# A change to a kernel

A Trainium2 kernel in raw Bass for eight cores. Each change is traced through the code before it is run; then its result is given, and at the end why.

## The inputs

From the reference program:

~~~python
D_MODEL = 1024
BATCH = 32
SEQ = 256
DEPTH = 4
DEC_BATCH = 4
DEC_SEQ = 2048
PAST_LEN = 256
GRID_W = 64
N_MIXERS = 3
D_FF = 4 * D_MODEL
D_RNN = D_MODEL
LRU_BLOCK = 256
N_LRU_BLOCKS = D_RNN // LRU_BLOCK
LRU_CONV_W = 4
LRU_C = 8.0
CONF_CONV_W = 31
NA_HEAD_DIM = 64
NA_HEADS = D_MODEL // NA_HEAD_DIM
NA_WIN_ROWS = 8
NA_WIN_COLS = 16
Q_BLOCK = 128
ATT_SCALE = NA_HEAD_DIM ** -0.5
EPS = 1e-6
N_LRU_LAYERS = (DEPTH + 2) // 3
N_CONV_LAYERS = (DEPTH + 1) // 3
N_NA_LAYERS = DEPTH // 3
F32 = jnp.float32
def setup_inputs(seed: int = 0) -> dict:
    key = jax.random.key(seed)
    ks = iter(jax.random.split(key, 48))
    def nrm(shape, s):
        return jax.random.normal(next(ks), shape, F32) * s
    d = D_MODEL
    u = jax.random.uniform(next(ks), (N_LRU_LAYERS, 2, D_RNN), F32, 0.9, 0.999)
    a_base = u ** (1.0 / LRU_C)
    lru_lambda = jnp.log(a_base) - jnp.log1p(-a_base)
    return {
        'x_prompt': nrm((BATCH, SEQ, d), 1.0),
        'x_sample': nrm((DEC_BATCH, DEC_SEQ, d), 1.0),
        'state_lru': nrm((DEC_BATCH, N_LRU_LAYERS, 2, D_RNN), 0.5),
        'cache_k': nrm((DEC_BATCH, N_NA_LAYERS, PAST_LEN, NA_HEADS, NA_HEAD_DIM), 1.0),
        'cache_v': nrm((DEC_BATCH, N_NA_LAYERS, PAST_LEN, NA_HEADS, NA_HEAD_DIM), 1.0),
        'c': nrm((DEC_BATCH, d), 1.0),
        'c_ctx': nrm((d,), 1.0),
        'w_mod': nrm((DEPTH, d, 6 * d), 0.5 * d ** -0.5),
        'b_mod': nrm((DEPTH, 6 * d), 0.02),
        'w_ff1': nrm((DEPTH, d, D_FF), d ** -0.5),
        'w_ff2': nrm((DEPTH, D_FF, d), D_FF ** -0.5),
        'lru_w_in': nrm((N_LRU_LAYERS, d, 2 * D_RNN), d ** -0.5),
        'lru_conv_w': nrm((N_LRU_LAYERS, LRU_CONV_W, D_RNN), LRU_CONV_W ** -0.5),
        'lru_conv_b': nrm((N_LRU_LAYERS, D_RNN), 0.02),
        'lru_w_a': nrm((N_LRU_LAYERS, 2, N_LRU_BLOCKS, LRU_BLOCK, LRU_BLOCK), LRU_BLOCK ** -0.5),
        'lru_b_a': nrm((N_LRU_LAYERS, 2, D_RNN), 0.02),
        'lru_w_x': nrm((N_LRU_LAYERS, 2, N_LRU_BLOCKS, LRU_BLOCK, LRU_BLOCK), LRU_BLOCK ** -0.5),
        'lru_b_x': nrm((N_LRU_LAYERS, 2, D_RNN), 0.02),
        'lru_lambda': lru_lambda,
        'lru_w_out': nrm((N_LRU_LAYERS, D_RNN, d), D_RNN ** -0.5),
        'conf_w_pw1': nrm((N_CONV_LAYERS, d, 2 * d), d ** -0.5),
        'conf_b_pw1': nrm((N_CONV_LAYERS, 2 * d), 0.02),
        'conf_dw_w': nrm((N_CONV_LAYERS, CONF_CONV_W, d), CONF_CONV_W ** -0.5),
        'conf_dw_b': nrm((N_CONV_LAYERS, d), 0.02),
        'conf_ln_g': 1.0 + nrm((N_CONV_LAYERS, d), 0.02),
        'conf_ln_b': nrm((N_CONV_LAYERS, d), 0.02),
        'conf_w_pw2': nrm((N_CONV_LAYERS, d, d), d ** -0.5),
        'conf_b_pw2': nrm((N_CONV_LAYERS, d), 0.02),
        'na_w_qkv': nrm((N_NA_LAYERS, d, 3 * d), d ** -0.5),
        'na_w_o': nrm((N_NA_LAYERS, d, d), d ** -0.5),
        'na_rpb': nrm((N_NA_LAYERS, NA_HEADS, 2 * NA_WIN_ROWS - 1, 2 * NA_WIN_COLS - 1), 0.1),
        'final_g': 1.0 + nrm((d,), 0.02),
    }
~~~

## The kernel

This version passes the check below. Parts that the changes do not touch are left out, as marked.

~~~python
import numpy as np
from contextlib import ExitStack
import concourse.bass as bass
import concourse.mybir as mybir
from concourse.bass_utils import run_bass_kernel_spmd
F32 = mybir.dt.float32
BF16 = mybir.dt.bfloat16
ALU = mybir.AluOpType
AF = mybir.ActivationFunctionType
T = 2048
D = 1024
NCH = 8
TB = 512
NTB = 4
# ... lines 15 to 19 left out
def _smalls_layout():
    off = {}
    cur = 0
    def add(name, n):
        nonlocal cur
        off[name] = (cur, n)
# ... lines 26 to 57 left out
class Waits:
    def __init__(self, engine):
        self.engine = engine
        self.held = {}
    def wait_ge(self, sem, value):
        if value > self.held.get(sem.name, 0):
            self.engine.wait_ge(sem, value)
            self.held[sem.name] = value
# ... lines 66 to 70 left out
def att_banks():
    groups = []
    for g in range(4):
# ... lines 74 to 81 left out
        for js in local:
            bank, off = [], 0
            for j in js:
                qs = []
                for i in range(4 * g, 4 * g + 4):
                    lo, hi = max(0, i - 2), min(15, i + 2)
                    if i < 2:
                        lo, hi = 0, 3
                    elif i > 13:
                        lo, hi = 12, 15
# ... lines 92 to 120 left out
    return ADDS[s + 1]
def weight_tiles():
    tiles = []
    for l in range(LAYERS):
# ... lines 125 to 131 stand in the diff
        else:
            tiles += [('qkv', 0, c) for c in range(NCH)]
            tiles += [('wo', 0, hf) for hf in range(2)]
        for g in range(NG):
            tiles += [('ff1', l, 2 * g), ('ff1', l, 2 * g + 1), ('ff2', l, 2 * g), ('ff2', l, 2 * g + 1)]
    return tiles
TILES = weight_tiles()
TILE_AT = {t: n for n, t in enumerate(TILES)}
# ... lines 140 to 145 left out
def build_program():
# ... lines 147 to 153 left out
    w_mod = din('w_mod', [4, D, 6 * D])
# ... lines 155 to 175 left out
    with es:
# ... lines 177 to 186 left out
        cch = sb('cch', [128, 2, 32], F32)
        gb2 = sb('gb2', [128, 8], F32)
        hbias = sb('hbias', [128, 64], F32)
        wm3 = sb('wm3', [128, 64], F32)
        quart = sb('quart', [128, 1], F32)
        scr = sb('scr', [128, 18496], F32)
        ps = es.enter_context(nc.psum_tensor('ps', [128, 8, 512], F32))
        def sem(name):
            return es.enter_context(nc.semaphore(name))
# ... lines 196 to 202 stand in the diff
        s_ldo = sem('ld_o')
        s_sty = [sem('st_y%d' % i) for i in range(4)]
        s_ones, s_scb, s_cexp, s_cch = sem('ones'), sem('scb'), sem('cexp'), sem('cch')
        s_modmm, s_mod = sem('modmm'), sem('mod')
        s_sq, s_stat, s_ln, s_rstd = sem('sq'), sem('stat'), sem('ln'), sem('rstd')
        s_tmp, s_ha, s_hv = sem('tmp'), sem('h_act'), sem('h_dve')
        s_f1, s_relu, s_hid, s_f2, s_fres = sem('f1'), sem('relu'), sem('hid'), sem('f2'), sem('fres')
        s_lrec, s_ltap, s_lcv, s_lg, s_lt = sem('lrec'), sem('ltap'), sem('lcv'), sem('lg'), sem('lt')
        s_lx, s_lb, s_lsc, s_lgm, s_lge = sem('lx'), sem('lb'), sem('lsc'), sem('lgm'), sem('lge')
        s_ly, s_lst, s_lo, s_lres = sem('ly'), sem('lst'), sem('lo'), sem('lres')
        s_stx, s_rla = sem('st_x'), sem('reload_a')
        s_rl = [sem('reload%d' % i) for i in range(4)]
        s_pw1, s_sg, s_zp, s_tw, s_dw, s_yev = sem('pw1'), sem('sg'), sem('zp'), sem('tw'), sem('dw'), sem('yev')
        s_ysq, s_ybf, s_cst, s_cln, s_csq = sem('ysq'), sem('ybf'), sem('cst'), sem('cln'), sem('csq')
        s_cini, s_gb2, s_xb2, s_t1, s_zs = sem('cini'), sem('gb2'), sem('xb2'), sem('t1'), sem('zs')
        s_pw2, s_cres, s_ldt = sem('pw2'), sem('cres'), sem('ld_dwt')
        s_zf = [sem('z_phase%d' % i) for i in range(2)]
        s_zb = [sem('z_back%d' % i) for i in range(4)]
        s_ninit, s_qkv, s_qev, s_kvf, s_kvb = sem('ninit'), sem('qkv'), sem('qev'), sem('kvf'), sem('kvb')
        s_S, s_add, s_exp, s_pv = sem('S'), sem('add'), sem('exp'), sem('pv')
        s_den, s_R, s_on, s_no, s_nres = sem('den'), sem('R'), sem('on'), sem('no'), sem('nres')
        s_out = sem('out')
        def S(name, idx=None):
# ... lines 226 to 231 left out
        def scr_bf16(off, n):
            return scr[:, off:off + n // 2].bitcast(BF16)
# ... lines 234 to 236 left out
        eps_ap = S('eps', 0)
        one_ap = S('one', 0)
        def n_f1(l, g, tb, c):
            return ((l * NG + g) * NTB + tb) * G + c + 1
# ... lines 241 to 247 stand in the diff
                return s_f1, n_f1(l, k // 2, NTB - 1, G - 1)
            if kind == 'ff2':
                return s_f2, n_f2(l, k // 2, NTB - 1, NCH - 1)
            if kind == 'lin':
                return s_lgm, l * 8 + 2 * k + 2
            if kind == 'lax':
                return s_lg, (l * 8 + 4 * k + 4) * 8
            if kind == 'lout':
# ... lines 256 to 265 left out
        def wtile(t):
            return wr[TILE_AT[t] % 4]
        hid = scr_bf16(0, G * T).rearrange("p (c n) -> p c n", c=G)
        rl = [scr_f32(8192 + 512 * i, 512) for i in range(3)]
# ... lines 270 to 276 stand in the diff
        lset = [[xflat[:, 6144 * u + 2048 * i:6144 * u + 2048 * i + 2048] for i in range(3)] for u in range(2)]
        lH = xflat[:, 12288:14336]
# ... lines 279 to 285 stand in the diff
            return u if d == 0 else 1 - u
        def n_unit(j, c, u):
            return (j * 8 + c) * 2 + u
        tw = [scr[:, 576 * i:576 * i + 576].bitcast(BF16)[:, 0:1152].rearrange("p (s n) -> p s n", s=9) for i in range(4)]
        dwtab = scr[:, 2304:3456].rearrange("p (g n) -> p g n", g=32)
        ybf = [scr[:, 3488 + 256 * i:3744 + 256 * i].bitcast(BF16) for i in range(2)]
        ysq = [scr[:, 4000 + 256 * i:4256 + 256 * i].bitcast(BF16) for i in range(2)]
        zsrc = [scr[:, 8192 + 1152 * i:9344 + 1152 * i].bitcast(BF16) for i in range(2)]
# ... lines 294 to 318 left out
        def h_out(r, tb, c):
            dst = h[:, c, tb * TB:(tb + 1) * TB]
# ... lines 321 to 324 left out
            if r == 5:
                return sqs[tb % 2][:, c, :]
            return h[:, c, tb * TB:(tb + 1) * TB]
        def tensor_program(pe):
# ... lines 329 to 337 stand in the diff
                        mm = pe.matmul(ps[:, bank, col:col + 1], wt[:, k, j * 128:(j + 1) * 128], scb[:, k:k + 1],
                                       start=(k == 0), stop=(k == 7))
                mm.then_inc(s_modmm, 1)
            def h_ready(r, tb):
# ... lines 342 to 351 left out
            def lru(l, j):
                r1, r, base = 2 * l, 2 * l + 1, j * 8
                def win(c):
                    w.wait_ge(*tile_ready(TILE_AT['lin', j, c // 2]))
                    return wtile(('lin', j, c // 2))[:, 0:4096].rearrange("p (k n) -> p k n", k=8)
                def rec(c, off, tb):
                    wt, col = win(c), 256 + c % 2 * 128
                    for k in range(NCH):
                        mm = pe.matmul(psf[:, off + tb * TB:off + (tb + 1) * TB], wt[:, k, col:col + 128],
# ... lines 361 to 373 stand in the diff
                        for t2 in range(2):
                            tb = 2 * lru_half(d, u) + t2
                            for k in range(2):
                                mm = pe.matmul(ps[:, 4 + 2 * (q % 2) + t2, :],
# ... lines 378 to 388 stand in the diff
                            mm = pe.matmul(ps[:, tb, :], wt[:, k, col:col + 128], h[:, k, tb * TB:(tb + 1) * TB],
                                           start=(k == 0), stop=(k == NCH - 1))
                    mm.then_inc(s_lgm, 1)
                for tb in range(3):
                    h_ready(r1, tb)
                    rec(0, 0, tb)
                for tb in range(2):
                    rec(1, 2048, tb)
                h_ready(r1, 3)
                rec(0, 0, 3)
                w.wait_ge(s_ln, r1 * NTB + 4)
# ... lines 400 to 423 stand in the diff
                    for oc in range(NCH):
                        v = tb * NCH + oc
                        w.wait_ge(*tile_ready(TILE_AT['lout', j, oc // 4]))
                        if v >= 4:
                            w.wait_ge(s_lres, j * 32 + v - 3)
                        else:
                            w.wait_ge(s_lge, base + 8)
                        for k in range(NCH):
                            w.wait_ge(s_ly, (base + k) * 2 + 2)
# ... lines 433 to 438 left out
            def conf(l):
                r1, r = 2 * l, 2 * l + 1
                for c in range(NCH):
# ... lines 442 to 444 left out
                    for tb in range(NTB):
# ... lines 446 to 450 left out
                        elif i == 3:
                            w.wait_ge(s_ln, r1 * NTB + 4)
                            w.wait_ge(s_mod, mod_base(l) + 4)
# ... lines 454 to 494 left out
            def qkv_out(x):
                c, p = x // 12, x % 12
                wt = wtile(('qkv', 0, c))[:, 0:3072].rearrange("p (k n) -> p k n", k=8)
# ... lines 498 to 506 left out
                else:
                    w.wait_ge(s_mod, mod_base(2) + 4)
# ... lines 509 to 641 left out
        def scalar_program(act):
# ... lines 643 to 662 left out
            def root(r, tb):
# ... lines 664 to 670 left out
                act.activation(out=rstd[tb % 2], in_=ps[:, 6, :], func=AF.Ln, bias=eps_ap,
                               scale=1.0 / D).then_inc(s_ln, 1)
                w.wait_ge(s_ln, i + 1)
                act.activation(out=rstd[tb % 2], in_=rstd[tb % 2], func=AF.Exp, scale=-0.5).then_inc(s_rstd, 1)
# ... lines 675 to 681 stand in the diff
                               scale=mod[:, l, a + 8 + c:a + 9 + c]).then_inc(s_ha, 1)
            def lru(l, j):
                base = j * 8
                ocw, ocb = SM_OFF['lru_cw'][0], SM_OFF['lru_cb'][0]
# ... lines 686 to 718 stand in the diff
                w.wait_ge(s_tmp, (2 * l * NTB + 4) * NCH)
                if j:
# ... lines 721 to 731 stand in the diff
                    if c:
                        w.wait_ge(s_ly, (base + c) * 2)
                    table('gelu_apprx_tanh_and_others')
                    act.activation(out=lG, in_=psf[:, 0:2048], func=AF.Gelu_apprx_tanh).then_inc(s_lge, 1)
                tail(2 * l + 1, True)
            def conf(l):
# ... lines 738 to 740 left out
                for c in range(NCH):
                    for tb in range(NTB):
# ... lines 743 to 746 left out
                        act.activation(out=sg[i % 2], in_=ps[:, (2 * i + 1) % 8, :], func=AF.Sigmoid,
                                       bias=sm[:, ob1 + 8 + c:ob1 + 9 + c]).then_inc(s_sg, 1)
                for g in range(32):
# ... lines 750 to 753 left out
                    act.activation(out=yf(g), in_=ps[:, g % 4, :], func=AF.Identity, bias=db).then_inc(s_yev, 1)
                    if g >= 2:
                        w.wait_ge(s_cst, g - 1)
                    act.activation(out=ysq[g % 2], in_=ps[:, g % 4, :], func=AF.Square, bias=db).then_inc(s_ysq, 1)
                table('natural_log_exp_and_others')
                w.wait_ge(s_cln, 3)
                act.activation(out=crstd, in_=crstd, func=AF.Ln, bias=eps_ap).then_inc(s_csq, 1)
                w.wait_ge(s_csq, 1)
                act.activation(out=crstd, in_=crstd, func=AF.Exp, scale=-0.5).then_inc(s_csq, 1)
                table('silu_and_others')
                for g in range(32):
# ... lines 765 to 767 left out
                    act.activation(out=zst[g % 4], in_=yf(g), func=AF.Silu, bias=sm[:, olb + g:olb + g + 1],
                                   scale=sm[:, olg + g:olg + g + 1]).then_inc(s_zs, 1)
# ... lines 770 to 778 left out
            def denominators(u):
# ... lines 780 to 785 left out
                act.activation(out=R, in_=R, func=AF.Exp, scale=-1.0).then_inc(s_R, 1)
            def attention(l):
# ... lines 788 to 791 left out
                for s in range(NSTEP):
# ... lines 793 to 796 left out
                    if b < 2:
                        w.wait_ge(s_S, s + 1)
                        act.activation(out=PT[s % 3], in_=ps[:, 2 * (s % 2):2 * (s % 2) + 2, :], func=AF.Exp,
                                       bias=sm[:, ocb + 7:ocb + 8]).then_inc(s_exp, 1)
                    else:
# ... lines 802 to 805 left out
                        act.activation(out=PT[s % 3][:, :, 0:n], in_=ps[:, 2 * (s % 2):2 * (s % 2) + 2, 0:n],
                                       func=AF.Exp).then_inc(s_exp, 1)
# ... lines 808 to 848 left out
            act.activation(out=cch[:, 0, :], in_=sm[:, o:o + n], func=AF.Exp, scale=-1.0).then_inc(s_cexp, 1)
            w.wait_ge(s_cexp, 1)
            act.activation(out=cch[:, 0, :], in_=cch[:, 0, :], func=AF.Ln, bias=one_ap).then_inc(s_cexp, 1)
# ... lines 852 to 866 left out
        def vector_program(dve):
            w = Waits(dve)
            def mod_add(l, lo, hi, bank):
                o = SM_OFF['bmod'][0] + l * 48
                dve.tensor_tensor(out=mod[:, l, lo:hi], in0=ps[:, bank, lo:hi], in1=sm[:, o + lo:o + hi],
                                  op=ALU.add).then_inc(s_mod, 1)
            def mod_one(l, a, done):
                w.wait_ge(s_mod, mod_base(l) + done)
                dve.tensor_scalar(out=mod[:, l, a:a + 8], in0=mod[:, l, a:a + 8], scalar1=1.0, scalar2=None,
                                  op0=ALU.add).then_inc(s_mod, 1)
            def times_root(r, tb, c):
# ... lines 878 to 881 left out
                    if n % 2 == 0:
                        w.wait_ge(s_ha, n // 2 + 1)
                    else:
                        w.wait_ge(s_hv, n // 2 + 1)
# ... lines 886 to 892 stand in the diff
                                      op0=ALU.mult, op1=ALU.add).then_inc(s_hv, 1)
            def final(tb, c):
                n = tb * NCH + c
                w.wait_ge(s_rstd, 2 * LAYERS * NTB + tb + 1)
# ... lines 897 to 899 left out
                dve.scalar_tensor_tensor(out=stg[n % 4], in0=xs(c, tb), scalar=sm[:, o + c:o + c + 1],
                                         in1=rstd[tb % 2], op0=ALU.mult, op1=ALU.mult).then_inc(s_out, 1)
            def lru(l, j):
                base, r = j * 8, 2 * l + 1
                ocw, oh0 = SM_OFF['lru_cw'][0], SM_OFF['h0'][0]
# ... lines 905 to 911 stand in the diff
                            (dst[:, :, 0:255], src[:, :, 1:256], sm[:, k0 + 2:k0 + 3]),
                            (dst[:, :, 0:254], src[:, :, 2:256], sm[:, k0 + 3:k0 + 4]),
                            (dst[:, 1:8, 0:1], src[:, 0:7, 255:256], wm3[:, v * 4:v * 4 + 1]),
                            (dst[:, 0:7, 255:256], src[:, 1:8, 0:1], wm3[:, v * 4 + 2:v * 4 + 3]),
                            (dst[:, 0:7, 254:256], src[:, 1:8, 0:2], wm3[:, v * 4 + 3:v * 4 + 4])]
                    for i, (o, x, wt) in enumerate(taps):
                        if i:
                            w.wait_ge(s_lcv, v * 7 + i)
                        dve.scalar_tensor_tensor(out=o, in0=x, scalar=wt, in1=o, op0=ALU.mult, op1=ALU.add).then_inc(s_lcv, 1)
                    w.wait_ge(s_lcv, v * 7 + 6)
                    if c >= 4:
# ... lines 923 to 935 stand in the diff
                        st = A[:, lo + (SEG - 1 if d else 0):lo + HT:SEG]
# ... lines 937 to 942 stand in the diff
                        idx = (j * 2 + d) * 8 + c
                        lo = lru_half(d, u) * HT
                        if u == 0:
                            init = sm[:, oh0 + idx:oh0 + idx + 1]
                        else:
                            w.wait_ge(s_lsc, n * 2)
                            init = lH[:, HT:HT + 1] if d else lH[:, HT - 1:HT]
                        if d == 0:
                            part = slice(lo, lo + HT)
                        else:
# ... lines 953 to 959 stand in the diff
                    for o, x in ((o0, lH[:, SEG - 1:HT:SEG]), (o0 + 4, C[:, HT + SEG - 1:T:SEG]),
                                 (o1, C[:, 0:HT:SEG]), (o1 + 4, lH[:, HT:T:SEG])):
# ... lines 962 to 983 stand in the diff
                        w.wait_ge(s_lo, j * 32 + v + 1)
                        if oc < 3:
                            w.wait_ge(s_rla, 16 * (j + 1))
                        else:
                            w.wait_ge(s_rl[tb], 16 * (j + 1))
                        dve.scalar_tensor_tensor(out=xs(oc, tb), in0=ps[:, v % 4, :], scalar=mod[:, l, 16 + oc:17 + oc],
                                                 in1=xs(oc, tb), op0=ALU.mult, op1=ALU.add).then_inc(s_lres, 1)
                        tail_products(r, tb, oc)
                tail_end(r)
            def conf(l):
                r = 2 * l + 1
                ob1, ob2, omk = SM_OFF['cf_b1'][0], SM_OFF['cf_b2'][0], SM_OFF['mask32'][0]
                def taps(g):
# ... lines 997 to 999 left out
                    dve.tensor_tensor(out=tw[g % 4].rearrange("p s (q c) -> p (s q) c", q=4),
                                      in0=dwtab[:, g, :].unsqueeze(2).to_broadcast([128, 36, 32]),
                                      in1=sm[:, omk:omk + 32].unsqueeze(1).to_broadcast([128, 36, 32]),
                                      op=ALU.mult).then_inc(s_tw, 1)
# ... lines 1004 to 1009 left out
                dve.tensor_tensor(out=gb2[:], in0=mod[:, l, 16:24], in1=sm[:, ob2:ob2 + 8], op=ALU.mult).then_inc(s_gb2, 1)
                for c in range(NCH):
# ... lines 1012 to 1015 left out
                    for tb in range(NTB):
                        i = c * 4 + tb
                        w.wait_ge(s_sg, i + 1)
                        for s2 in range(2):
                            dve.scalar_tensor_tensor(
# ... lines 1021 to 1024 left out
                                op1=ALU.mult).then_inc(s_zp, 1)
                    w.wait_ge(s_zp, c * 12 + 8)
                    dve.tensor_scalar(out=zr[:, 1:32, 0:4], in0=zr[:, 0:31, 64:68], scalar1=m_ap, scalar2=None,
                                      op0=ALU.mult).then_inc(s_zp, 1)
                    dve.tensor_scalar(out=zr[:, 0:31, 68:72], in0=zr[:, 1:32, 4:8], scalar1=m_ap, scalar2=None,
                                      op0=ALU.mult).then_inc(s_zp, 1)
# ... lines 1031 to 1036 left out
                for g in range(32):
# ... lines 1038 to 1043 left out
                    if g % 4 == 0:
                        c = g // 4
                        dve.tensor_scalar(out=xT[:, c, :], in0=xT[:, c, :], scalar1=gb2[:, c:c + 1], scalar2=None,
                                          op0=ALU.add).then_inc(s_xb2, 1)
                w.wait_ge(s_cst, 32)
                dve.tensor_scalar(out=cmean, in0=ps[:, 4, :], scalar1=1.0 / D, scalar2=None, op0=ALU.mult).then_inc(s_cln, 1)
                w.wait_ge(s_cln, 1)
                dve.tensor_tensor(out=crstd, in0=cmean, in1=cmean, op=ALU.mult).then_inc(s_cln, 1)
# ... lines 1052 to 1054 left out
                for g in range(32):
# ... lines 1056 to 1058 left out
                    dve.tensor_tensor(out=yf(g), in0=yf(g), in1=crstd, op=ALU.mult).then_inc(s_t1, 1)
                w.wait_ge(s_xb2, 8)
                for tb in range(NTB):
                    for oc in range(NCH):
                        v = tb * NCH + oc
                        w.wait_ge(s_pw2, v + 1)
                        for s2 in range(2):
                            x = xs(oc, tb)[:, 256 * s2:256 * s2 + 256].rearrange("p (u q) -> p q u", q=4)
                            y = ps[:, v % 4, :].rearrange("p (q s u) -> p s q u", q=4, s=2)[:, s2]
                            dve.scalar_tensor_tensor(out=x, in0=y, scalar=mod[:, l, 16 + oc:17 + oc], in1=x, op0=ALU.mult,
                                                     op1=ALU.add).then_inc(s_cres, 1)
                        tail_products(r, tb, oc)
                tail_end(r)
            def kv_bf16(x):
# ... lines 1073 to 1080 left out
                else:
                    if c >= 2:
                        w.wait_ge(s_pv, (c - 1) * 4 * NB)
                    dst = Va[c % 2][:, 4 * tb:4 * tb + 4, :].rearrange("p t (a f) -> p t a f", a=3)[:, :, 0:3:2, :]
# ... lines 1085 to 1095 left out
            def add_bias(s):
# ... lines 1097 to 1099 left out
                for (j, i0, n, off, pieces) in BANKS[g][b]:
                    for (sl, m, o) in pieces:
                        dst = ps[:, 2 * (s % 2):2 * (s % 2) + 2, o * 128:(o + m) * 128]
                        tt = dve.tensor_tensor(out=dst, in0=dst, in1=Fb[c % 2][:, :, sl * 128:(sl + m) * 128], op=ALU.add)
                tt.then_inc(s_add, 1)
            def normalise(u):
                c, g = u // 4, u % 4
                w.wait_ge(s_R, u + 1)
                if c < NCH - 1:
                    if u >= 4:
                        w.wait_ge(s_sto[g], 16 * c)
                    dst = ost[g]
                else:
                    w.wait_ge(s_qkv, 12 * NCH)
                    dst = h[:, c, g * TB:(g + 1) * TB]
# ... lines 1115 to 1169 left out
            def mlp(l):
                r = 2 * l + 1
                for g in range(NG):
                    if g == NG - 1 and l + 1 < LAYERS:
                        w.wait_ge(s_modmm, (l + 2) * 12)
# ... lines 1175 to 1178 left out
                    for tb in range(NTB):
                        for c in range(G):
# ... lines 1181 to 1183 left out
                            dve.tensor_tensor(out=hid[:, c, tb * TB:(tb + 1) * TB], in0=q, in1=q,
                                              op=ALU.mult).then_inc(s_hid, 1)
                    for tb in range(NTB):
                        for oc in range(NCH):
# ... lines 1188 to 1191 left out
                            dve.scalar_tensor_tensor(out=xs(oc, tb), in0=ps[:, 3 + (v - 1) % 3, :],
                                                     scalar=mod[:, l, 40 + oc:41 + oc], in1=xs(oc, tb), op0=ALU.mult,
                                                     op1=ALU.add).then_inc(s_fres, 1)
# ... lines 1195 to 1200 left out
            dve.tensor_scalar(out=cch[:, 1, :], in0=cch[:, 0, :], scalar1=-4.0, scalar2=None,
                              op0=ALU.mult).then_inc(s_cch, 1)
            dve.tensor_scalar(out=cch[:, 0, :], in0=cch[:, 0, :], scalar1=-8.0, scalar2=None,
                              op0=ALU.mult).then_inc(s_cch, 1)
            o = SM_OFF['lru_ba'][0]
            dve.tensor_scalar(out=hbias[:], in0=sm[:, o:o + 64], scalar1=0.5, scalar2=None, op0=ALU.mult).then_inc(s_cch, 1)
            o = SM_OFF['lru_cw'][0]
            dve.tensor_scalar(out=wm3[:], in0=sm[:, o:o + 64], scalar1=m_ap, scalar2=None, op0=ALU.mult).then_inc(s_cch, 1)
            dve.memset(quart[:], 0.25).then_inc(s_cch, 1)
            w.wait_ge(s_cch, 5)
            w.wait_ge(s_modmm, 4)
# ... lines 1212 to 1224 left out
        def gpsimd_program(pool):
            w = Waits(pool)
            def load_tile(n):
                if n >= len(TILES):
                    return
                kind, l, k = TILES[n]
                slot = wr[n % 4]
                k8 = slot[:, 0:4096].rearrange("p (k n) -> p k n", k=8)
                k4 = slot[:, 0:4096].rearrange("p (k n) -> p k n", k=4)
                if n >= 4:
                    w.wait_ge(*tile_done(n - 4))
                s = s_w[n % 4]
                def rows(ap):
                    return ap.rearrange("(k p) n -> p k n", p=128)
                if kind == 'ff1':
                    pool.dma_start(out=k8, in_=rows(w_ff1[l, :, k * 512:(k + 1) * 512])).then_inc(s, 16)
                elif kind == 'ff2':
                    pool.dma_start(out=k4, in_=rows(w_ff2[l, k * 512:(k + 1) * 512, :])).then_inc(s, 16)
                elif kind == 'lin':
                    pool.dma_start(out=k8[:, :, 0:256], in_=rows(lru_w_in[l, :, k * 256:(k + 1) * 256])).then_inc(s, 16)
                    pool.dma_start(out=k8[:, :, 256:512],
                                   in_=rows(lru_w_in[l, :, D + k * 256:D + (k + 1) * 256])).then_inc(s, 16)
                elif kind == 'lax':
                    for i in range(2):
                        m4 = slot[:, 2048 * i:2048 * i + 2048].rearrange("p (k m n) -> p k m n", k=2, m=4)
                        for d in range(2):
                            pool.dma_start(out=m4[:, :, 2 * d, :], in_=rows(lru_w_a[l, d, 2 * k + i])).then_inc(s, 16)
                            pool.dma_start(out=m4[:, :, 2 * d + 1, :], in_=rows(lru_w_x[l, d, 2 * k + i])).then_inc(s, 16)
                elif kind == 'lout':
                    pool.dma_start(out=k8, in_=rows(lru_w_out[l, :, k * 512:(k + 1) * 512])).then_inc(s, 16)
                elif kind == 'pw1':
                    pool.dma_start(out=k8[:, :, 0:256], in_=rows(conf_w_pw1[0, :, k * 256:(k + 1) * 256])).then_inc(s, 16)
                    pool.dma_start(out=k8[:, :, 256:512],
                                   in_=rows(conf_w_pw1[0, :, D + k * 256:D + (k + 1) * 256])).then_inc(s, 16)
                elif kind == 'pw2':
                    pool.dma_start(out=k8, in_=rows(conf_w_pw2[0, :, k * 512:(k + 1) * 512])).then_inc(s, 16)
                elif kind == 'qkv':
                    m3 = slot[:, 0:3072].rearrange("p (k n) -> p k n", k=8)
                    for i in range(3):
                        pool.dma_start(out=m3[:, :, 128 * i:128 * (i + 1)],
                                       in_=rows(na_w_qkv[0, :, i * D + k * 128:i * D + (k + 1) * 128])).then_inc(s, 16)
                elif kind == 'wo':
# ... lines 1267 to 1276 stand in the diff
                        load_tile(n)
            def load_mlp(l):
                n = TILE_AT['ff1', l, 0]
                for g in range(NG):
                    load_tile(n + 4 * g)
                    load_tile(n + 4 * g + 1)
                    if l + 1 < LAYERS and g < 3:
# ... lines 1284 to 1290 left out
                        for i in range(3):
                            load_mod(l + 1, 4 * g + i)
                    load_tile(n + 4 * g + 2)
                    load_tile(n + 4 * g + 3)
                    if l + 1 < LAYERS and g < 3:
                        load_mod(l + 1, 4 * g + 3)
            for cg in range(4):
                load_mod(0, cg)
# ... lines 1299 to 1315 stand in the diff
            na0 = TILE_AT['qkv', 0, 0]
            for n in range(4):
                load_tile(na0 + n)
            w.wait_ge(s_f2, n_f2(1, NG - 1, NTB - 1, NCH - 1))
# ... lines 1320 to 1339 left out
        def sync_program(sp):
# ... lines 1341 to 1345 left out
            def reload(j, src):
                w.wait_ge(s_lsc, n_unit(j, 7, 0) * 2 + 2)
                sp.dma_start(out=xT[:, 0:3, :], in_=src[:, 0:3, :]).then_inc(s_rla, 16)
                w.wait_ge(s_ly, (j * 8 + 8) * 2)
# ... lines 1350 to 1354 left out
            sp.dma_start(out=scr[:, 2304:3456], in_=dwt[:, :]).then_inc(s_ldt, 16)
# ... lines 1356 to 1499 left out
    for core in range(8):
# ... lines 1501 to 1531 left out
    for core in range(4):
# ... lines 1533 to 1538 left out
    for core in range(4):
# ... lines 1540 to 1544 left out
~~~

## The check

Each version is built for the chip and then run in the instruction-level simulator with its race detector on. The run must end, and the outputs must be finite and agree with the reference within bounds. A version can fail by a data race, a semaphore race, a deadlock, NaN or inf, wrong values, a read of memory that it has not written, or a refusal by the build. The simulator fills memory that was never written with NaN and refuses most reads of bytes that still belong to an earlier tile.

## Change 1, to the kernel above

~~~diff
--- before.py
+++ after.py
@@ -125,7 +125,7 @@
         if l % 3 == 0:
             j = l // 3
             tiles += [('lin', j, 0), ('lax', j, 0), ('lin', j, 1), ('lin', j, 2)]
-            tiles += [('lax', j, 1), ('lin', j, 3), ('lout', j, 0), ('lout', j, 1)]
+            tiles += [('lin', j, 3), ('lax', j, 1), ('lout', j, 0), ('lout', j, 1)]
         elif l % 3 == 1:
             tiles += [('pw1', 0, g) for g in range(4)]
             tiles += [('pw2', 0, hf) for hf in range(2)]
@@ -196,7 +196,7 @@
         s_ldx = [sem('ld_x%d' % i) for i in range(4)]
         s_lds, s_ctx, s_sts = sem('ld_smalls'), sem('ld_ctx'), sem('st_state')
         s_ldf = [sem('ld_f%d' % i) for i in range(2)]
-        s_m = [sem('w_mod%d' % i) for i in range(3)]
+        s_m = [sem('w_mod%d' % i) for i in range(4)]
         s_w = [sem('w_slot%d' % i) for i in range(4)]
         s_stkv = [sem('st_kv%d' % i) for i in range(3)]
         s_sto = [sem('st_o%d' % i) for i in range(4)]
@@ -241,7 +241,7 @@
         def n_f2(l, g, tb, oc):
             return ((l * NG + g) * NTB + tb) * NCH + oc + 1
         def mod_base(l):
-            return 0 if l == 0 else 6 + 4 * (l - 1)
+            return 0 if l == 0 else 8 + 4 * (l - 1)
         def tile_done(n):
             kind, l, k = TILES[n]
             if kind == 'ff1':
@@ -270,7 +270,11 @@
         rstd = [scr_f32(9728 + 512 * i, 512) for i in range(2)]
         tmps = [scr_f32(10752 + 512 * i, 512) for i in range(3)]
         wm = [scr_bf16(12288 + 2048 * i, 4096).rearrange("p (k n) -> p k n", k=8) for i in range(3)]
-        wm0 = [scr_bf16(2048 + 2048 * i, 4096).rearrange("p (k n) -> p k n", k=8) for i in range(3)]
+        wm0 = [scr_bf16(o, 4096).rearrange("p (k n) -> p k n", k=8) for o in (2048, 4096, 6144, 12288)]
+        MOD_SLOT = [n if n < 4 else 1 - n % 2 if n < 11 else 1 if n == 11 else n % 3 for n in range(48)]
+        MOD_READY = [16 * MOD_SLOT[:n + 1].count(MOD_SLOT[n]) for n in range(48)]
+        MOD0 = [(4, 5), (6, 7), (8, 9), (10,), (11,)]
+        MOD_PRIOR = [max([i for i in range(n) if MOD_SLOT[i] == MOD_SLOT[n]], default=-1) for n in range(48)]
         stg = [scr_f32(12288 + 512 * i, 512) for i in range(4)]
         HT = T // 2
         xflat = xT[:].rearrange("p c n -> p (c n)")
@@ -279,7 +283,8 @@
         lG = xflat[:, 14336:16384]
         ly = [scr[:, 1024 * c:1024 * c + 1024].bitcast(BF16) for c in range(8)]
         xfb = [scr[:, 8192 + 1024 * i:9216 + 1024 * i].bitcast(BF16) for i in range(4)]
-        xf = [scr[:, 12288 + 2048 * i:14336 + 2048 * i] for i in range(3)]
+        xfr = [scr[:, o:o + 2048] for o in (12288, 14336, 16384, 6144)]
+        xf = [xfr[c % 4] for c in range(7)] + [xfr[0]]
         psf = ps[:].rearrange("p b n -> p (b n)")
         GATES = [(0, 0), (0, 1), (1, 0), (1, 1)]
         def lru_half(d, u):
@@ -329,9 +334,9 @@
             w = Waits(pe)
             def mod_tile(l, cg, bank):
                 n = l * 12 + cg
-                w.wait_ge(s_m[n % 3], 16 * (n // 3 + 1))
+                w.wait_ge(s_m[MOD_SLOT[n]], MOD_READY[n])
                 w.wait_ge(s_mod, mod_base(l) if l else 0)
-                wt = wm[n % 3] if l else wm0[n % 3]
+                wt = wm[MOD_SLOT[n]] if l else wm0[MOD_SLOT[n]]
                 for j in range(4):
                     col = cg * 4 + j
                     for k in range(8):
@@ -361,13 +366,14 @@
                                        h[:, k, tb * TB:(tb + 1) * TB], start=(k == 0), stop=(k == NCH - 1))
                     if tb == NTB - 1:
                         mm.then_inc(s_lrec, 1)
-                def units(c, u):
+                def units(c, u, products=(0, 1, 2, 3)):
                     n = c // 2
                     w.wait_ge(*tile_ready(TILE_AT['lax', j, n // 2]))
                     w.wait_ge(s_lcv, (base + 2 * n + 2) * 7)
                     wax = wtile(('lax', j, n // 2))[:, n % 2 * 2048:n % 2 * 2048 + 2048].rearrange(
                         "p (k m n) -> p k m n", k=2, m=4)
-                    for q, (g, d) in enumerate(GATES):
+                    for q in products:
+                        g, d = GATES[q]
                         i = n_unit(j, c, u) * 4 + q
                         if i % 64 >= 2:
                             w.wait_ge(s_lt, i - 1)
@@ -378,11 +384,15 @@
                                                wax[:, k, 2 * d + g, c % 2 * 128:(c % 2 + 1) * 128],
                                                xfb[(2 * n + k) % 4][:, tb * TB:(tb + 1) * TB], start=(k == 0), stop=(k == 1))
                         mm.then_inc(s_lg, 1)
+                def ahead(c):
+                    return {0: [3], 1: [4], 2: [5], 3: [6], 5: [7]}.get(c, [])
                 def gate(c):
-                    if c + 2 < NCH:
-                        w.wait_ge(s_lcv, (base + c + 2) * 7 + 6)
-                    else:
+                    for a in ahead(c):
+                        w.wait_ge(s_lcv, (base + a) * 7 + 6)
+                    if c:
                         w.wait_ge(s_lge, base + c)
+                    if l == 0 and c == 4:
+                        w.wait_ge(s_mod, 6)
                     wt, col = win(c), c % 2 * 128
                     for tb in range(NTB):
                         for k in range(NCH):
@@ -400,24 +410,33 @@
                 rec(1, 2048, 2)
                 w.wait_ge(s_mod, mod_base(l) + (4 if l else 2))
                 rec(1, 2048, 3)
+                w.wait_ge(s_lcv, base * 7 + 6)
+                for tb in range(NTB):
+                    rec(2, 0, tb)
                 units(0, 0)
                 for c in range(NCH):
-                    units(c, 1)
-                    if c + 2 < NCH:
+                    units(c, 1, (0, 1))
+                    for a in ahead(c):
                         if c == 0:
-                            w.wait_ge(s_lcv, base * 7 + 6)
+                            w.wait_ge(s_lcv, (base + 2) * 7 + 6)
                         else:
                             w.wait_ge(s_lge, base + c)
                         if l == 0 and c:
-                            w.wait_ge(s_mod, 2 + min(c, 3))
-                        for tb in range(NTB):
-                            rec(c + 2, 0, tb)
+                            w.wait_ge(s_mod, 2 + min(c, 5))
+                        rec(a, 0, 0)
+                        rec(a, 0, 1)
+                    units(c, 1, (2,))
+                    for a in ahead(c):
+                        rec(a, 0, 2)
+                    units(c, 1, (3,))
+                    for a in ahead(c):
+                        rec(a, 0, 3)
                     if c + 1 < NCH:
                         units(c + 1, 0)
                     gate(c)
-                    if l == 0 and c < 3:
+                    if l == 0 and c < 5:
                         w.wait_ge(s_lge, c + 1)
-                        for cg in range(4 + 3 * c, min(7 + 3 * c, 12)):
+                        for cg in MOD0[c]:
                             mod_tile(0, cg, 0)
                 wout = [wtile(('lout', j, i))[:, 0:4096].rearrange("p (k n) -> p k n", k=8) for i in range(2)]
                 for tb in range(NTB):
@@ -675,7 +694,7 @@
             def shift(r, tb, c):
                 i = (r * NTB + tb) * NCH + c
                 l, a = r // 2, 24 * (r % 2)
-                w.wait_ge(s_mod, mod_base(l) + (2 if r == 0 else 6 if l == 0 else 4))
+                w.wait_ge(s_mod, mod_base(l) + (2 if r == 0 else 8 if l == 0 else 4))
                 w.wait_ge(s_tmp, i + 1)
                 act.activation(out=h_out(r, tb, c), in_=h_in(r, tmps[i % 3]), func=AF.Identity,
                                bias=mod[:, l, a + c:a + c + 1],
@@ -686,33 +705,43 @@
                 def tap(c):
                     v, off = base + c, 2048 if c == 1 else 0
                     w.wait_ge(s_lrec, v + 1)
-                    if c >= 3:
-                        w.wait_ge(s_lb, n_unit(j, c - 3, 1) * 4 + 1)
-                    act.activation(out=xf[c % 3], in_=psf[:, off:off + 2048], func=AF.Identity,
+                    prior = 4 if c == 7 else c - 4
+                    if prior >= 0:
+                        w.wait_ge(s_lb, n_unit(j, prior, 1) * 4 + 1)
+                    act.activation(out=xf[c], in_=psf[:, off:off + 2048], func=AF.Identity,
                                    bias=sm[:, ocb + v:ocb + v + 1],
                                    scale=sm[:, ocw + v * 4 + 1:ocw + v * 4 + 2]).then_inc(s_ltap, 1)
-                def unit(c, u):
+                def tanh(c, u, q):
                     A, B, C = lset[u]
+                    n, (g, d) = n_unit(j, c, u), GATES[q]
+                    lo, idx, b0 = lru_half(d, u) * HT, (j * 2 + d) * 8 + c, 2048 + 1024 * (q % 2)
+                    w.wait_ge(s_lg, n * 4 + q + 1)
+                    act.activation(out=(B if g else A)[:, lo:lo + HT], in_=psf[:, b0:b0 + HT], func=AF.Tanh, scale=0.5,
+                                   bias=hbias[:, 32 * g + idx:32 * g + idx + 1]).then_inc(s_lt, 1)
+                def decay(c, u, i, d):
+                    A, B, C = lset[u]
+                    lo, idx = lru_half(d, u) * HT, (j * 2 + d) * 8 + c
+                    w.wait_ge(s_lt, n_unit(j, c, u) * 4 + 2)
+                    act.activation(out=(A if i else C)[:, lo:lo + HT], in_=A[:, lo:lo + HT], func=AF.Exp,
+                                   scale=cch[:, i, idx:idx + 1], bias=cch[:, i, idx:idx + 1]).then_inc(s_lx, 1)
+                def unit(c, u, extra=()):
+                    C = lset[u][2]
                     n = n_unit(j, c, u)
                     if c:
                         w.wait_ge(s_lsc, n_unit(j, c - 1, u) * 2 + 2)
                     table('exp_and_others')
-                    for q, (g, d) in enumerate(GATES):
-                        lo = lru_half(d, u) * HT
-                        idx = (j * 2 + d) * 8 + c
-                        w.wait_ge(s_lg, n * 4 + q + 1)
-                        b0 = 2048 + 1024 * (q % 2)
-                        act.activation(out=(B if g else A)[:, lo:lo + HT], in_=psf[:, b0:b0 + HT], func=AF.Tanh, scale=0.5,
-                                       bias=hbias[:, 32 * g + idx:32 * g + idx + 1]).then_inc(s_lt, 1)
+                    tanh(c, u, 0)
+                    tanh(c, u, 1)
                     if c and u:
                         w.wait_ge(s_ly, (base + c) * 2)
-                    w.wait_ge(s_lt, n * 4 + 2)
-                    for i, dst in ((0, C), (1, A)):
-                        for d in range(2):
-                            lo = lru_half(d, u) * HT
-                            idx = (j * 2 + d) * 8 + c
-                            act.activation(out=dst[:, lo:lo + HT], in_=A[:, lo:lo + HT], func=AF.Exp,
-                                           scale=cch[:, i, idx:idx + 1], bias=cch[:, i, idx:idx + 1]).then_inc(s_lx, 1)
+                    decay(c, u, 0, 0)
+                    decay(c, u, 0, 1)
+                    tanh(c, u, 2)
+                    tanh(c, u, 3)
+                    for a in extra:
+                        tap(a)
+                    decay(c, u, 1, 0)
+                    decay(c, u, 1, 1)
                     table('sqrt_and_others')
                     w.wait_ge(s_lx, n * 5 + 2)
                     act.activation(out=C, in_=C, func=AF.Sqrt, scale=-0.25, bias=quart[:]).then_inc(s_lx, 1)
@@ -721,11 +750,10 @@
                     w.wait_ge(s_stx, 64)
                 tap(0)
                 tap(1)
+                tap(2)
                 unit(0, 0)
                 for c in range(NCH):
-                    unit(c, 1)
-                    if c + 2 < NCH:
-                        tap(c + 2)
+                    unit(c, 1, {0: [3], 1: [4], 2: [5], 3: [6], 5: [7]}.get(c, []))
                     if c + 1 < NCH:
                         unit(c + 1, 0)
                     w.wait_ge(s_lgm, base + c + 1)
@@ -886,7 +914,7 @@
                 dve.tensor_tensor(out=tmps[i % 3], in0=xs(c, tb), in1=rstd[tb % 2], op=ALU.mult).then_inc(s_tmp, 1)
                 if c % 2:
                     l, a = r // 2, 24 * (r % 2)
-                    w.wait_ge(s_mod, mod_base(l) + (2 if r == 0 else 6 if l == 0 else 4))
+                    w.wait_ge(s_mod, mod_base(l) + (2 if r == 0 else 8 if l == 0 else 4))
                     w.wait_ge(s_tmp, i + 1)
                     dve.tensor_scalar(out=h_out(r, tb, c), in0=h_in(r, tmps[i % 3]),
                                       scalar1=mod[:, l, a + 8 + c:a + 9 + c], scalar2=mod[:, l, a + c:a + c + 1],
@@ -905,7 +933,7 @@
                 def conv(c):
                     v, off = base + c, 2048 if c == 1 else 0
                     src = psf[:, off:off + 2048].rearrange("p (s w) -> p s w", s=8)
-                    dst = xf[c % 3].rearrange("p (s w) -> p s w", s=8)
+                    dst = xf[c].rearrange("p (s w) -> p s w", s=8)
                     k0 = ocw + v * 4
                     w.wait_ge(s_ltap, v + 1)
                     taps = [(dst[:, :, 1:256], src[:, :, 0:255], sm[:, k0:k0 + 1]),
@@ -923,13 +951,15 @@
                         w.wait_ge(s_lg, n_unit(j, c // 2 * 2 - 3, 1) * 4 + 4)
                     elif c >= 2:
                         w.wait_ge(s_ha, (2 * l * NTB + 4) * 4)
-                    dve.tensor_copy(out=xfb[c % 4], in_=xf[c % 3]).then_inc(s_lcv, 1)
-                def unit(c, u):
+                    dve.tensor_copy(out=xfb[c % 4], in_=xf[c]).then_inc(s_lcv, 1)
+                def times_x(c, u):
+                    A, B, C = lset[u]
+                    w.wait_ge(s_lt, n_unit(j, c, u) * 4 + 4)
+                    dve.scalar_tensor_tensor(out=B, in0=B, scalar=1.0, in1=xf[c], op0=ALU.add,
+                                             op1=ALU.mult).then_inc(s_lb, 1)
+                def gated(c, u):
                     A, B, C = lset[u]
                     n = n_unit(j, c, u)
-                    w.wait_ge(s_lt, n * 4 + 4)
-                    dve.scalar_tensor_tensor(out=B, in0=B, scalar=1.0, in1=xf[c % 3], op0=ALU.add,
-                                             op1=ALU.mult).then_inc(s_lb, 1)
                     w.wait_ge(s_lx, n * 5 + 5)
                     for d in range(2):
                         lo = lru_half(d, u) * HT
@@ -937,6 +967,9 @@
                         dve.tensor_scalar(out=st, in0=st, scalar1=m_ap, scalar2=None, op0=ALU.mult).then_inc(s_lb, 1)
                     w.wait_ge(s_lb, n * 4 + 1)
                     dve.tensor_tensor(out=B, in0=B, in1=C, op=ALU.mult).then_inc(s_lb, 1)
+                def scans(c, u):
+                    A, B, C = lset[u]
+                    n = n_unit(j, c, u)
                     out = C if u else lH
                     w.wait_ge(s_lb, n * 4 + 4)
                     for d in range(2):
@@ -953,7 +986,7 @@
                             part = slice(lo + HT - 1, lo - 1 if lo else None, -1)
                         dve.tensor_tensor_scan(out=out[:, part], data0=A[:, part], data1=B[:, part], initial=init,
                                                op0=ALU.mult, op1=ALU.add).then_inc(s_lsc, 1)
-                def finish(c):
+                def both(c):
                     v, C = base + c, lset[1][2]
                     w.wait_ge(s_lsc, n_unit(j, c, 1) * 2 + 2)
                     o0, o1 = (j * 16 + c) * 8, (j * 16 + 8 + c) * 8
@@ -962,22 +995,36 @@
                         dve.tensor_copy(out=stt[:, o:o + 4], in_=x).then_inc(s_lst, 1)
                     w.wait_ge(s_lst, v * 4 + 4)
                     dve.tensor_tensor(out=C, in0=lH, in1=C, op=ALU.add).then_inc(s_ly, 1)
+                def times_gate(c):
+                    v = base + c
                     w.wait_ge(s_ly, v * 2 + 1)
                     w.wait_ge(s_lge, v + 1)
-                    dve.tensor_tensor(out=ly[c], in0=C, in1=lG, op=ALU.mult).then_inc(s_ly, 1)
+                    dve.tensor_tensor(out=ly[c], in0=lset[1][2], in1=lG, op=ALU.mult).then_inc(s_ly, 1)
                 conv(0)
                 conv(1)
+                conv(2)
+                times_x(0, 0)
                 for c in range(NCH):
-                    unit(c, 0)
-                    if c + 2 < NCH:
-                        conv(c + 2)
-                    unit(c, 1)
-                    finish(c)
-                    if l == 0 and c < 3:
-                        w.wait_ge(s_modmm, min(7 + 3 * c, 12))
-                        mod_add(0, 16 + 12 * c, min(28 + 12 * c, 48), 0)
+                    gated(c, 0)
+                    if c:
+                        if l == 0 and c == 3:
+                            w.wait_ge(s_modmm, 10)
+                        times_gate(c - 1)
+                    if l == 0 and 1 <= c < 6:
+                        w.wait_ge(s_modmm, MOD0[c - 1][-1] + 1)
+                        mod_add(0, 4 * MOD0[c - 1][0], 4 * MOD0[c - 1][-1] + 4, 0)
+                    scans(c, 0)
+                    times_x(c, 1)
+                    for a in {0: [3], 1: [4], 2: [5], 3: [6], 5: [7]}.get(c, []):
+                        conv(a)
+                    gated(c, 1)
+                    scans(c, 1)
+                    both(c)
+                    if c + 1 < NCH:
+                        times_x(c + 1, 0)
+                times_gate(NCH - 1)
                 if l == 0:
-                    mod_one(0, 32, 5)
+                    mod_one(0, 32, 7)
                 for tb in range(NTB):
                     for oc in range(NCH):
                         v = tb * NCH + oc
@@ -1267,10 +1314,10 @@
                     pool.dma_start(out=k8, in_=rows(na_w_o[0, :, k * 512:(k + 1) * 512])).then_inc(s, 16)
             def load_mod(l, cg):
                 n = l * 12 + cg
-                if n >= 3:
-                    w.wait_ge(s_modmm, n - 2)
-                pool.dma_start(out=(wm if l else wm0)[n % 3], in_=w_mod[l, :, cg * 512:(cg + 1) * 512].rearrange(
-                    "(k p) n -> p k n", p=128)).then_inc(s_m[n % 3], 16)
+                if MOD_PRIOR[n] >= 0:
+                    w.wait_ge(s_modmm, MOD_PRIOR[n] + 1)
+                pool.dma_start(out=(wm if l else wm0)[MOD_SLOT[n]], in_=w_mod[l, :, cg * 512:(cg + 1) * 512].rearrange(
+                    "(k p) n -> p k n", p=128)).then_inc(s_m[MOD_SLOT[n]], 16)
             def load_mixer(l):
                 for n in range(TILE_AT['ff1', l, 0]):
                     if l == 0 or n > TILE_AT['ff2', l - 1, 2 * NG - 1]:
@@ -1299,17 +1346,18 @@
             load_tile(0)
             load_tile(1)
             load_tile(2)
-            for cg in range(4, 7):
+            load_mod(0, 4)
+            load_mod(0, 5)
+            load_tile(3)
+            load_mod(0, 6)
+            load_mod(0, 7)
+            load_tile(4)
+            for cg in range(8, 11):
                 load_mod(0, cg)
-            load_tile(3)
-            load_mod(0, 7)
-            load_mod(0, 8)
-            load_mod(0, 9)
-            load_tile(4)
-            load_mod(0, 10)
+            load_tile(5)
             load_mod(0, 11)
-            for n in range(5, 8):
-                load_tile(n)
+            load_tile(6)
+            load_tile(7)
             load_mlp(0)
             load_mixer(1)
             load_mlp(1)
~~~

### Trace

1. The hunks, in the diff's order.
 - `weight_tiles`: `lin 3` now precedes `lax 1`.
 - Semaphores: `s_m` grows from 3 to 4.
 - `mod_base` rises from 6 to 8 for later layers.
 - `wm0` gains a fourth buffer, with `MOD_SLOT`, `MOD_READY`, `MOD0` and `MOD_PRIOR` added.
 - `xf` becomes four buffers, one of them at word 6144 of `scr`.
 - PE: `mod_tile` uses the tables; `units` is split by product; `ahead` brings `rec` forward between products; `gate` waits change; the mod tiles are spread over c = 0..4.
 - ACT: `unit` is split into `tanh` and `decay`, with `tap` moved inside.
 - DVE: `unit` and `finish` are split into `times_x`, `gated`, `scans`, `both` and `times_gate`; `times_gate(c-1)` runs in trip c, and the mod adds are moved.
 - Pool: `load_mod` waits on `MOD_PRIOR`, and the load order changes.

2. Weight tiles. In layer 0, tiles 0..7 are lin0, lax0, lin1, lin2, lin3, lax1, lout0, lout1, in slots 0,1,2,3,0,1,2,3. lin3 waits for lin0's count `s_lgm` 2, which gate(1) gives. `rec(6)` needs lin3 in trip 3. lax1 waits for `s_lg` 32, which units(3,1) reaches in trip 3 before units(4,0) needs lax1. lout0 waits for lgm 4 and lout1 for lgm 6. Each source precedes its consumer on PE.

3. Mod slots. For n = 0..11, `MOD_SLOT` is 0,1,2,3,1,0,1,0,1,0,1,1. `MOD_PRIOR` for 4..11 is 1,0,4,5,6,7,8,10. Pool loads 4 and 5, then tile 3; 6 and 7 after modmm 5 and 6 (trip 0); tile 4; 8, 9, 10 after modmm 7, 8, 9; tile 5; 11 after modmm 11 (trip 3). Could Pool block PE in a cycle? Load 10 needs tile 8, computed in trip 2, so lax1 is queued before trip 3 ends. Load 11 needs tile 10, computed after gate(3). No cycle appears. `MOD_READY` counts 16 per load of the same slot, and each reload follows the prior tile's matmuls.

4. Counts. `s_mod` is 2 after the opening, then 3..7 from the adds in DVE trips 1..5, then 8 from `mod_one(0, 32, 7)`. `mod_base` 8 and the waits at 8 agree. PE waits 3, 4, 5 before `rec(4)`, `rec(5)`, `rec(6)`, 6 before gate(4) and 7 before `rec(7)`. Bank 0 is therefore free of the previous mod tile each time. DVE reaches each add after `gated(c,0)`, whose products PE issued in trip c-1, so no loop forms.

5. `xf` lifetimes. Buffers by c are 0,1,2,3,0,1,2,0. tap(4) waits for `times_x(0,1)`, tap(5) and tap(6) for c = 1 and 2, and tap(7) for `times_x(4,1)`. `s_lb` still rises in unit order: `times_x` 1, `gated` 3, so `n*4+1` and `n*4+4` hold. `xf[3]` at 6144..8191 lies over `ly[6]` and `ly[7]`, written in DVE trip 7 and after, past its last read in trip 3. `wm0[3]` lies over `xf[0]`; `rec(0)` needs h, which needs the first mod columns, hence modmm 4. These close.

6. PSUM and the gates. `rec(2)` waits for conv(0)'s six taps, `rec(3)` for conv(2)'s. Later `rec` calls wait for `s_lge`. gate(c) waits for the six taps of the chunk brought forward, so banks 0..3 are free. Products alternate between banks 4..5 and 6..7 with `s_lt` at i-1; the first two products wait for conv(1). conv(7) is in DVE trip 5, and units(6,0) waits for lcv 56 there. ACT issues tap(7) after its four tanh, so PE can finish the products. No cycle.

7. Shared arrays. `lset[1][2]` is rewritten by `decay` only after `s_ly` 2c, and `lG` likewise. `scans(c,0)` writes `lH` after `times_gate(c-1)` waited for the sum's increment `v*2+1`. The sqrt waits for two `lx` increments; `gated` waits for five. These hold.

8. `ly` against `wm0`. `ly[c]` covers words 1024c..1024c+1023. `wm0[0]` covers 2048..4095 (`ly[2]`, `ly[3]`) and `wm0[1]` covers 4096..6143 (`ly[4]`, `ly[5]`). Slot 0's last user is tile 9, in PE trip 2. DVE in trip 3 has `if l == 0 and c == 3: w.wait_ge(s_modmm, 10)` before `times_gate(2)`. That closes slot 0.

9. Slot 1's last user is tile 11. PE trip 4 runs gate(4), then `w.wait_ge(s_lge, c + 1)` with value 5, then `mod_tile(0, 11, 0)`, which reads words 4096..6143. DVE trip 5 runs `gated(5, 0)`, then `times_gate(4)`, which writes `ly[4]` at words 4096..5119, and only afterwards `w.wait_ge(s_modmm, MOD0[c - 1][-1] + 1)`, value 12. Does anything order the write after tile 11?

10. DVE's waits before that write: trip 4's add gave modmm 11, which covers tile 10 only. `gated(5,0)` waits for `s_lx` 55, from ACT's unit(5,0); its products units(5,0) precede gate(4) on PE. `times_gate(4)` waits for `s_ly` 9, DVE's own, and `s_lge` 5, from ACT's gelu(4), which follows `s_lgm` 5 of gate(4). All of these precede tile 11 on PE. The same gelu increment releases both PE's tile 11 and DVE's product.

11. The reverse order is not enforced either: PE waits on `s_lge` 5 and the load semaphore, neither implying `s_ly` 10. Pool's load of tile 11 waits for modmm 11, so its DMA write to 4096..6143 is also unordered with DVE's write. The Trainium skill's architecture page says engines run in parallel and synchronise only through semaphores, and that unsynced access to the same memory is a real hazard.

12. Overlap in time is likely. `s_lx` 55 comes before gelu(4) in ACT's order, so DVE may well sit waiting on gelu(4), as PE does. Then a 2048-element product and 32 weight loads with one-column matmuls start together on the same bytes.

13. Remaining places: from n = 12 the `wm` slots return to n % 3, and each prior (9, 11, 2, ...) is already retired on PE. Whether `wm[0]` is loaded after `xf[7]` is last read rests on lines left out.

14. Ranking: the only fault found is the `ly[4]` write against tile 11's load and read in `wm0[1]`, with the modmm 12 wait one statement too late. It lacks an ordering on every schedule and comes in layer 0. Corrupted modulation values would only follow it. The forecast is a data race.

Verdict before the run: it fails with a data race (chance of passing: 6 in 100).

### Result

The version failed with a data race.

~~~text
RaceCondition: Single-core race (core 0)
WRITE(scr) without proper synchronization with prior op WRITE(scr) that updates w_mod1 to 96, but this WRITE only waited on w_mod1 >= 80. The prior op is SDMA packets on SWDGE queue 0 (qPoolDynamic) engines 0,1,2,3,4,5,6,7,8,9,10,11,12,13,14,15 (#35 on engine 0).
Prior Instruction I-28892 :  PL DMACopy out=[dt.bfloat16@scr_set+8192:[[36992, 128], [512, 8], [1, 512]]] in=[dt.float32@w_mod_set+5632:[[6144, 128], [786432, 8], [1, 512]]] queue=qPoolDynamic mode=Copy oob_is_err=True cce_op=AluOpType.bypass single_packet=False ant_dge_precooked=False  update:S[w_mod1]+=16
Current Instruction I-23850 : DVE TensorTensor out=[dt.bfloat16@scr_set+8192:[[36992, 128], [1, 2048]]] in=[dt.float32@xT_set+10240:[[16384, 128], [1, 2048]], dt.float32@xT_set+14336:[[16384, 128], [1, 2048]]] op=AluOpType.mult  update:S[ly]++1
~~~

## Trying a fix

Steps 9 to 11 found this: w_mod1 at 96 is tile 11's load, slot 1's sixth; I-23850 is `ly[4]`. `s_modmm` 12 must precede `times_gate(4)`, like 10 in trip 3. Printed lines likewise leave load 12 unordered after `xf[7]`'s last read; `s_lb` 61 supplies it.

~~~diff
--- before.py
+++ after.py
@@ -1008,6 +1008,6 @@
                     gated(c, 0)
                     if c:
-                        if l == 0 and c == 3:
-                            w.wait_ge(s_modmm, 10)
+                        if l == 0 and c in (3, 5):
+                            w.wait_ge(s_modmm, MOD0[c - 1][-1] + 1)
                         times_gate(c - 1)
                     if l == 0 and 1 <= c < 6:
@@ -1317,4 +1317,6 @@
                 if MOD_PRIOR[n] >= 0:
                     w.wait_ge(s_modmm, MOD_PRIOR[n] + 1)
+                if n == 12:
+                    w.wait_ge(s_lb, n_unit(0, 7, 1) * 4 + 1)
                 pool.dma_start(out=(wm if l else wm0)[MOD_SLOT[n]], in_=w_mod[l, :, cg * 512:(cg + 1) * 512].rearrange(
                     "(k p) n -> p k n", p=128)).then_inc(s_m[MOD_SLOT[n]], 16)
~~~

`s_modmm` 12 follows tile 11's load and reads, so both are ordered before `ly[4]`. No cycle forms: tile 11 needs `s_lge` 5, whose gelu needs only `s_ly` 8 from trip 4. Pool's wait for `s_lb` 61 comes after both lout tiles are queued, so DVE still reaches it. No count or space changes. A second fault hidden behind the first, likely at left-out lines, remains the risk. Chance of passing: 82 in 100.

The patched version passed the check.

The pass confirms that `s_modmm` 12 before the product cures the fault; the patched version was not run on a chip. It gives up overlap of `ly[4]` with tile 11. The `s_lb` 61 wait guesses at left-out lines and is likely surplus: the old kernel passed with load 13 over chunk 7's `xf`. "needs only `s_ly` 8" is false: gelu(4) also waits for `s_lgm` 5.

## Why change 1 failed

The rule is the Trainium skill's architecture page: engines run in parallel and synchronise only through semaphores, so a wait must stand before the statement it protects. Before the change, `finish(2)` was followed by a wait for modmm 12, two trips before `ly[4]` was written. On a chip the values could be harmed, since gelu(4) releases both tile 11's reads and the overwrite.

The trace in hindsight. The forecast was right. Steps 9 to 11 decided it and hold; step 11 named the pair that the detector reported, the load of tile 11 against the write of `ly[4]`. The result does not name the PE read of step 12, whose closeness in time is a likelihood. Step 13 leaves one place to left-out lines: the load of `wm[0]` over `xf[7]`. The patched version adds a wait there, so its pass does not show whether those lines already order that load.

To carry over. When buffers that overlie one another are re-slotted and a consumer's work is moved a trip later, check for each overlaid buffer that a wait which covers its last load and last read, directly or through other waits, stands before the first overwriting statement, not merely in the same trip.
